# A change to a kernel

A Trainium2 kernel in raw Bass. Each change is traced through the code before it is run; then its result is given, and at the end why.

## The inputs

From the reference program:

~~~python
D_MODEL = 1024
BATCH = 1
SEQ = 512
DEPTH = 1
DEC_BATCH = 8
DEC_SEQ = 8
PAST_LEN = 4096
PAGE_SIZE = 128
N_HEADS = 8
HEAD_K = D_MODEL // N_HEADS
HEAD_V = D_MODEL // N_HEADS
QK_WIDTH = N_HEADS * HEAD_K
V_WIDTH = N_HEADS * HEAD_V
QKV_WIDTH = 2 * QK_WIDTH + V_WIDTH
SHORT_CONV = 4
CHUNK = 64
CONF_WIDTH = D_MODEL
CONF_KERNEL = 31
D_FF = 4 * D_MODEL
EPS = 1e-6
IN_WIDTH = QKV_WIDTH + 2 * N_HEADS + V_WIDTH + 2 * CONF_WIDTH + 2 * D_MODEL
kernel_name = 'hybrid_gdn_conformer_step'
_drawn_inputs = setup_inputs
def setup_inputs(seed: int = 0) -> dict:
    key = jax.random.key(seed)
    ks = jax.random.split(key, 24)
    nrm = jax.random.normal
    x_prompt = nrm(ks[0], (BATCH, SEQ, D_MODEL), jnp.float32)
    x_sample = nrm(ks[1], (DEC_BATCH, DEC_SEQ, D_MODEL), jnp.float32)
    state_delta = nrm(ks[2], (DEPTH, DEC_BATCH, N_HEADS, HEAD_K, HEAD_V), jnp.float32) * HEAD_K ** -0.5
    state_qkv_conv = nrm(ks[3], (DEPTH, DEC_BATCH, SHORT_CONV - 1, QKV_WIDTH), jnp.float32)
    state_conf_conv = nrm(ks[4], (DEPTH, DEC_BATCH, CONF_KERNEL - 1, CONF_WIDTH), jnp.float32)
    w_in = nrm(ks[5], (DEPTH, D_MODEL, IN_WIDTH), jnp.float32) * D_MODEL ** -0.5
    conv_qkv_w = nrm(ks[6], (DEPTH, SHORT_CONV, QKV_WIDTH), jnp.float32) * SHORT_CONV ** -0.5
    a_log = jnp.log(jax.random.uniform(ks[7], (DEPTH, N_HEADS), jnp.float32, 1.0, 16.0))
    dt = jnp.exp(jax.random.uniform(ks[8], (DEPTH, N_HEADS), jnp.float32, np.log(1e-3), np.log(1e-1)))
    dt_bias = dt + jnp.log(-jnp.expm1(-dt))
    delta_norm_g = 1.0 + 0.1 * nrm(ks[9], (DEPTH, HEAD_V), jnp.float32)
    conf_dw_w = nrm(ks[10], (DEPTH, CONF_KERNEL, CONF_WIDTH), jnp.float32) * CONF_KERNEL ** -0.5
    conf_dw_b = 0.02 * nrm(ks[11], (DEPTH, CONF_WIDTH), jnp.float32)
    conf_ln_g = 1.0 + 0.1 * nrm(ks[12], (DEPTH, CONF_WIDTH), jnp.float32)
    conf_ln_b = 0.02 * nrm(ks[13], (DEPTH, CONF_WIDTH), jnp.float32)
    w_out = nrm(ks[14], (DEPTH, D_MODEL, D_MODEL), jnp.float32) * D_MODEL ** -0.5
    g_pre_mix = 1.0 + 0.1 * nrm(ks[15], (DEPTH, D_MODEL), jnp.float32)
    g_post_mix = 1.0 + 0.1 * nrm(ks[16], (DEPTH, D_MODEL), jnp.float32)
    g_pre_ffn = 1.0 + 0.1 * nrm(ks[17], (DEPTH, D_MODEL), jnp.float32)
    g_post_ffn = 1.0 + 0.1 * nrm(ks[18], (DEPTH, D_MODEL), jnp.float32)
    w_up = nrm(ks[19], (DEPTH, D_MODEL, D_FF), jnp.float32) * D_MODEL ** -0.5
    w_down = nrm(ks[20], (DEPTH, D_FF, D_MODEL), jnp.float32) * D_FF ** -0.5
    return {'x_prompt': x_prompt, 'x_sample': x_sample,
            'state_delta': state_delta, 'state_qkv_conv': state_qkv_conv,
            'state_conf_conv': state_conf_conv,
            'w_in': w_in, 'conv_qkv_w': conv_qkv_w, 'a_log': a_log, 'dt_bias': dt_bias,
            'delta_norm_g': delta_norm_g, 'conf_dw_w': conf_dw_w, 'conf_dw_b': conf_dw_b,
            'conf_ln_g': conf_ln_g, 'conf_ln_b': conf_ln_b, 'w_out': w_out,
            'g_pre_mix': g_pre_mix, 'g_post_mix': g_post_mix, 'g_pre_ffn': g_pre_ffn,
            'g_post_ffn': g_post_ffn, 'w_up': w_up, 'w_down': w_down}
def setup_inputs(seed=0):
    import zlib
    import numpy as np
    out = dict(_drawn_inputs(seed))
    spreads = {}
    factors = {'conf_ln_b': 5.136}
    for name, (base, spread) in spreads.items():
        noise = np.random.default_rng([zlib.crc32(name.encode()), seed]).standard_normal(out[name].shape)
        drawn = base * np.exp(spread * noise) if base else spread * noise
        out[name] = jnp.asarray(drawn.astype(out[name].dtype))
    for name, factor in factors.items():
        out[name] = (out[name] * factor).astype(out[name].dtype)
    return out
~~~

## The kernel

This version passes the check below. Parts that the changes do not touch are left out, as marked.

~~~python
from contextlib import ExitStack
import numpy as np
import concourse.bass as bass
import concourse.mybir as mybir
F32 = mybir.dt.float32
F32R = mybir.dt.float32r
BF16 = mybir.dt.bfloat16
ACT = mybir.ActivationFunctionType
ALU = mybir.AluOpType
P = 128
D = 1024
H = 8
KB = D // P
# ... lines 14 to 16 left out
TOK = SEQ + SMP
HALF = TOK // 2
TILES = SEQ // P
QK_TAPS, CF_TAPS = 4, 31
EXT = SEQ + QK_TAPS - 1
EXS = LS + QK_TAPS - 1
GXT = SEQ + CF_TAPS - 1
GXS = LS + CF_TAPS - 1
EPS = 1e-6
BIG = 1e30
FFN_GROUPS = 4
# ... lines 28 to 34 stand in the diff
LEVELS_S = 3
Z, GA, GB, CA, CB, Q, K, V = range(8)
FIRST = {0: CA, 1: CB, 2: Q, 3: K, 4: V}
MIDDLE = {0: Q, 1: K, 2: V, 3: CA, 4: CB, 5: Z, 6: GA}
LAST = {0: Z, 1: GA, 2: GB, 3: GB, 4: GB, 5: GB, 6: GB, 7: GB, 8: GB, 9: GB}
# ... lines 40 to 46 left out
W_BUF = ((0, 1, 0, 1, 2), (0, 1, 0, 1, 0, 1, 2), (0, 1) * 5)
RAW_BACK, RAW_BACK_LAST = (3, 3, 3, 7, 4, 4, 4), (3, 3, 3, 7, 4, 4, 4, 4, 4, 4)
W_BACK, W_BACK_LAST = (3, 3, 2, 2, 2, 2, 7), (3, 3) + (2,) * 8
OUT_RAW = (18, 18, 18, 10)
OUT_BANKS = (2, 3, 0, 1)
# ... lines 52 to 59 stand in the diff
OFF, _o = {}, 0
for _n, _w in _LAYOUT:
    OFF[_n] = (_o, _o + _w)
    _o += _w
CONSTS = _o
WIDE = OFF["big"][0]
PARAMS = ["pre_mix", "post_mix", "pre_ffn", "post_ffn", "ln_g", "ln_b", "delta_g"]
TAPW = 3 * QK_TAPS + CF_TAPS + 1
HALO = 3 * NS * (QK_TAPS - 1) + NS * (CF_TAPS - 1)
def build(nc, x_t, w_all, w_log, log_par, consts, params, taps, halos, s_in,
          y_out, s_prompt, s_sample, qkv_rows, conf_rows):
    with ExitStack() as ctx:
        def sb(name, width, dt=F32):
            return ctx.enter_context(nc.sbuf_tensor(name, [P, width], dt))
        def sem(name):
            return ctx.enter_context(nc.semaphore(name))
        names = [("kn", TOK), ("qn", TOK), ("eg", TOK), ("dm", TOK), ("db", TOK), ("at", TOK),
# ... lines 77 to 82 left out
                 ("us", SMP), ("cs0", SMP), ("cs1", SMP), ("sig", TOK), ("zs", TOK)]
        work_at = -(-nc.sbuf_base // 32) * 32
# ... lines 85 to 91 left out
        xt = nc.alloc_sbuf_tensor_at("xt", [P, KB, TOK], F32, offset=work_at)
        f_hi = nc.alloc_sbuf_tensor_at("f_hi", [P, KB, TOK], F32R, offset=work_at + 4 * KB * TOK)
        f_lo = nc.alloc_sbuf_tensor_at("f_lo", [P, KB, TOK], F32R, offset=work_at + 8 * KB * TOK)
        f_tmp = nc.alloc_sbuf_tensor_at("f_tmp", [P, 4, TOK], F32, offset=work_at + 12 * KB * TOK)
        w_more = [nc.alloc_sbuf_tensor_at(f"w_more{i}", [P, 2, KB, P], F32R, offset=work_at + 4 * at_)
# ... lines 97 to 103 stand in the diff
        conf_at = -(-nc.sbuf_base // 32) * 32
        conf = blocks("conf")
        p_hi = nc.alloc_sbuf_tensor_at("p_hi", [P, KB, TOK], F32R, offset=conf_at)
        p_lo = nc.alloc_sbuf_tensor_at("p_lo", [P, KB, TOK], F32R, offset=gate_at)
        raw = ctx.enter_context(nc.sbuf_tensor("raw", [P, RING, KB, P], F32))
        w_hi = ctx.enter_context(nc.sbuf_tensor("w_hi", [P, 3, KB, P], F32R))
        w_lo = ctx.enter_context(nc.sbuf_tensor("w_lo", [P, 3, KB, P], F32R))
# ... lines 111 to 120 left out
        csum = sb("csum", TOK)
        ps = ctx.enter_context(nc.psum_tensor("ps", [P, 8, 512], F32))
        mask_at = sum(w for _, w in names[:[nm for nm, _ in names].index("u")])
        mask_in = work[:, mask_at:mask_at + CONSTS - WIDE]
        inv, log_rows = v["zs"], v["vt"][0:2 * H, 0:TOK]
        def con(nm, rows=P):
            a, b = OFF[nm]
            return cst[0:rows, a:b] if b <= WIDE else masks[0:rows, a - WIDE:b - WIDE]
# ... lines 129 to 134 left out
        def pcol(nm, k):
            a = PARAMS.index(nm) * KB + k
            return par[:, a:a + 1]
# ... lines 138 to 141 left out
        def g2(i):
            return ps[:, 4 + i:6 + i, 0:HALF]
        def two(ap):
            return ap.rearrange("p (a b) -> p a b", a=2)
# ... lines 146 to 157 left out
        def half_ps(h):
            return ps[:, h, 0:HALF]
# ... lines 160 to 178 left out
        G, GAM, EGAM, KOF, BETA = range(5)
# ... lines 180 to 186 left out
        y_stored = sem("y_stored")
        w_high, w_low, job_done = sem("w_high"), sem("w_low"), sem("job_done")
        act_read = sem("act_read")
        dve_read = sem("dve_read")
# ... lines 191 to 194 left out
        squares, sums, scale = sem("squares"), sem("sums"), sem("scale")
# ... lines 196 to 220 left out
        var_ps, xc_pair = sem("var_ps"), sem("xc_pair")
        ln_scale, ln_scaled, b_silu, b_gated = sem("ln_scale"), sem("ln_scaled"), sem("b_silu"), sem("b_gated")
        mixed = sem("mixed")
        y_sq, y_sum, ms_ps, ms_scale = sem("y_sq"), sem("y_sum"), sem("ms_ps"), sem("ms_scale")
# ... lines 225 to 231 stand in the diff
        def first(n):
            return isinstance(n, int) and n == 0
        def n_is(n, i):
            return isinstance(n, int) and n == i
# ... lines 236 to 254 left out
        def landed_out(m, off):
            return 16 * (2 * (m - 8) + OUT_RAW[(off + 2) % RING] + off // RING + 1)
        def w_buf(n, j):
            return W_BUF[0 if first(n) else 2 if last(n) else 1][j]
# ... lines 259 to 264 stand in the diff
            b = {0: 2, 3: 0, 4: 1}[off] if n_is(m, 8) else \
                (2, None, 0, 1)[off] if n_is(m, 9) and off < 4 else off % 2
            return w_hi[:, b], w_lo[:, b]
        def half_of(ap, h):
            return ap[:, h * HALF:(h + 1) * HALF]
        def out_ps(i):
            return half_ps(OUT_BANKS[i % 4])
        def lead_ps(j, h):
# ... lines 273 to 278 stand in the diff
            nm = ("c4", "extq", "extk", "extv", "qc", "kc", "vc", "gext")[k]
            return v[nm][:, 0:TOK]
        mid_sum, out_sum = sem("mid_sum"), sem("out_sum")
        o_log, f_square, tmi_ready = sem("o_log"), sem("f_square"), sem("tmi_ready")
        masks_landed, pair_sums = sem("masks_landed"), sem("pair_sums")
        y_ready_p, out_scaled_p = sem("y_ready_p"), sem("out_scaled_p")
        out_gained = sem("out_gained")
# ... lines 286 to 288 left out
        def _(sp):
            def proj_weights(n, j):
                at = base(n) + j
                if first(n):
                    if j == 4:
                        sp.wait_ge(w_high, 1)
                        sp.wait_ge(w_low, 1)
                else:
                    back = RAW_BACK_LAST[j] if last(n) else RAW_BACK[j]
                    sp.wait_ge(w_high, at - back + 1)
                    sp.wait_ge(w_low, at - back + 1)
# ... lines 300 to 302 left out
            def weights(m, off):
                j = 8 * m + off
                r = (off + 2) % RING
                sp.wait_ge(w_high, j - RING + 1)
                sp.wait_ge(w_low, j - RING + 1)
# ... lines 308 to 369 left out
            with sp.Fori(2, H) as n:
# ... lines 371 to 374 left out
            sp.wait_ge(head_out, H + 1)
            for h in range(2):
                sp.dma_start(xt[:, :, h * HALF:(h + 1) * HALF],
                             x_t[:, :, h * HALF:(h + 1) * HALF]).then_inc(x_again[h], 16)
# ... lines 379 to 391 stand in the diff
        @block.tensor
        def _(pe):
            mm = nc.tensor.matmul
            def segment(m, off, i, hi, lo, waits=None, free=()):
                if i == 0:
                    pe.wait_ge(w_high, 8 * m + off + 1)
                    pe.wait_ge(w_low, 8 * m + off + 1)
# ... lines 399 to 401 left out
                u, l_ = weight(m, off)
                for k in (2 * i, 2 * i + 1):
                    if waits:
                        pe.wait_ge(waits[0], waits[1] + k + 1)
                    for p3, (a, b) in enumerate(((u, hi), (l_, hi), (u, lo))):
                        for h in range(2):
                            r = mm(ps[:, 2 * w + h, 0:HALF], a[:, k],
                                   b[:, k, h * HALF:(h + 1) * HALF],
                                   start=k == 0 and p3 == 0, stop=k == KB - 1 and p3 == 2)
                if i == 3:
                    r.then_inc(job_done, 2)
            def dense(n, s):
                done = sum(spread(n)[:s])
                for i in range(done, done + spread(n)[s]):
                    j, r = divmod(i, PASS_MM)
                    if first(n):
                        j += 2
                    h, r = divmod(r, PASS_MM // 2)
                    k, p3 = divmod(r, 3)
                    at, w = base(n) + j, w_buf(n, j)
                    if r == 0:
                        if h == 0:
                            pe.wait_ge(w_high, at + 1)
                            pe.wait_ge(w_low, at + 1)
                        if last(n) and j == 8:
                            pe.wait_ge(ln_scaled, KB)
                        elif last(n) and j == 9:
                            pe.wait_ge(act_read, 2 * at - 3 + h)
                        else:
                            pe.wait_ge(act_read, 2 + h if first(n) and j == 2 else 2 * at - 1 + h)
# ... lines 432 to 436 left out
                    if r == PASS_MM // 2 - 1:
                        t.then_inc(job_done, 1)
            def half_mm(dst, m, off, h, k):
                u, l_ = weight(m, off)
# ... lines 441 to 444 left out
            def ones_half(dst, src):
                return mm(dst, con("ones"), src, start=True, stop=True)
            def ones_sum(dst, src, start=True, stop=True):
                for h in range(2):
                    r = mm(dst[:, h], con("ones"), src[:, h * HALF:(h + 1) * HALF],
                           start=start, stop=stop)
                return r
            def raw_job(j):
                pe.wait_ge(w_high, j + 1)
# ... lines 454 to 487 left out
            def phase(n):
                gdn, proj = not first(n), not last(n)
                segs = 0
                for s in range(32):
# ... lines 492 to 626 left out
                    if s == (30 if last(n) else 31):
                        pe.wait_ge(o_sq, n)
                        pe.wait_ge(o_read, 2 * n)
                        ones_sum(g2(2), v["gk"]).then_inc(o_sums, 1)
                    if last(n) and s == 13:
                        pe.wait_ge(csum_done, H + 1)
                        ones_sum(job_ps(1), csum).then_inc(mu_ps, 1)
# ... lines 634 to 644 left out
            def out_job(i, ks):
                h, j = divmod(i, H)
                if ks[0] == 0:
                    if h == 0:
                        pe.wait_ge(w_high, OUT_JOB0 + j + 1)
                        pe.wait_ge(w_low, OUT_JOB0 + j + 1)
                    pe.wait_ge(act_read, 125 + i)
# ... lines 652 to 655 left out
                if ks[-1] == KB - 1:
                    r.then_inc(job_done, 1)
# ... lines 658 to 661 left out
            for i in range(2, 2 * H):
                out_job(i, range(KB))
                if i == H:
                    pe.wait_ge(y_sum, H)
                    ones_half(half_ps(4), half_of(csum, 0)).then_inc(ms_ps, 1)
            def lead():
                for j in range(LEAD):
                    pe.wait_ge(w_high, FFN_JOB0 + j + 1)
                    pe.wait_ge(w_low, FFN_JOB0 + j + 1)
                    pe.wait_ge(act_read, 141 + j)
                    for k in range(KB):
# ... lines 673 to 675 left out
                        if j == 0 and k == 3:
                            pe.wait_ge(y_sum, 2 * H)
                            ones_half(half_ps(5), half_of(csum, 1)).then_inc(ms_ps, 1)
                    r.then_inc(job_done, 1)
                pe.wait_ge(act_read, 144)
                for k in range(KB):
                    pe.wait_ge(in_ready, 32 + k + 1)
                    for j in range(LEAD):
                        r = half_mm(lead_ps(j, 1), 9, j, 1, k)
                        if k == KB - 1:
                            r.then_inc(job_done, 1)
            def group(gr, tail=False):
                m = 2 * gr + 9
                if first(gr):
                    lead()
                for j in range(LEAD if first(gr) else 0, 8):
# ... lines 692 to 710 stand in the diff
            out = []
            for j in range(10 if last(n) else PER):
                if half_slot(n, j, 1) + 1 != s:
                    continue
                if last(n):
                    out += [(n, j + 2)] if j < 8 else []
                elif j < 4:
                    out.append((n, j + 2))
                elif j < 6:
# ... lines 720 to 738 left out
        def _(act):
            A = nc.scalar.activation
            def log_exp():
                act.preload_act_table_set("natural_log_exp_and_others")
            def proj_split(n, j):
                act.wait_ge(raw_landed[raw_slot(n, j)], landed(n, j))
                if first(n):
                    if j in (2, 3):
                        act.wait_ge(job_done, 2 * (j - 1))
                else:
                    act.wait_ge(job_done, 2 * (base(n) + j - w_back(n, j) + 1))
                nc.scalar.copy(w_hi[:, w_buf(n, j)], raw[:, raw_slot(n, j)]).then_inc(w_high, 1)
            OUT_FREE = {1: (var_ps, 1), 2: (ln_scale, 2), 3: (job_done, 126), 4: (job_done, 128), 5: (o_sums, H),
                        7: (states_stored, 32 * H)}
            LEAD_FREE = {0: (job_done, 137), 1: (head_out, H + 2), 2: (job_done, 140), 3: (job_done, 141)}
            def split(m, off):
                act.wait_ge(raw_landed[(off + 2) % RING], landed_out(m, off))
# ... lines 756 to 761 stand in the diff
                    act.wait_ge(job_done, 16 * m + 2 * off - 2)
                nc.scalar.copy(weight(m, off)[0], raw[:, (off + 2) % RING]).then_inc(w_high, 1)
            act.sem_inc(o_log, 1)
            act.wait_ge(par_landed, 16)
            for k in range(KB):
                if k % 2 == 0:
                    act.wait_ge(x_landed[k // 2], 16)
                A(p_hi[:, k], xt[:, k], ACT.Copy, scale=pcol("pre_mix", k)).then_inc(raw_high, 1)
# ... lines 770 to 772 left out
            for k in range(4):
                A(o_a[:, 2 * k:2 * k + 2], xt[:, 2 * k:2 * k + 2], ACT.Square).then_inc(squares, 1)
            proj_split(0, 2)
            log_exp()
            act.wait_ge(consts_landed, 16)
            act.wait_ge(sums, 1)
            A(two(inv), g2(0), ACT.Ln, scale=1.0 / D, bias=con("eps")).then_inc(scale, 1)
            act.wait_ge(scale, 1)
            A(inv, inv, ACT.Exp, scale=-0.5).then_inc(scale, 1)
            for k in range(KB):
                act.wait_ge(x_scaled, k + 1)
                A(in_hi[:, k], o_a[:, k], ACT.Copy, scale=pcol("pre_mix", k)).then_inc(high_ready, 1)
                if k == 4:
                    act.wait_ge(pair_read, 1)
                    act.sem_inc(act_read, 2)
                    act.wait_ge(pair_read, 2)
                    A(v["sig"], v["sig"], ACT.Sigmoid).then_inc(act_read, 2)
            def logits():
                sc = v["um"][:, 200:440]
                lp = g(3)[:, 0:80].rearrange("p (t c) -> p t c", t=5)
                log_exp()
                act.wait_ge(log_landed, 32)
                A(sc[:, 160:168], lpar[:, H:2 * H], ACT.Exp)
# ... lines 796 to 800 left out
                A(sc[:, 80:120], sc[:, 40:80], ACT.Exp, scale=-1.0).then_inc(log_act, 1)
                act.wait_ge(log_act, 3)
                A(sc[:, 120:160], sc[:, 80:120], ACT.Ln, bias=1.0).then_inc(log_act, 1)
            def decay_exps():
                act.wait_ge(log_dve, 5)
                A(cols[:, 80:120], g(2)[:, 0:40], ACT.Exp).then_inc(cols_ready, 1)
                A(cols[:, 120:160], g(2)[:, 64:104], ACT.Exp).then_inc(cols_ready, 1)
# ... lines 808 to 811 left out
            def square_k(n):
                act.wait_ge(act_conv, 3 * n + 2)
                A(v["vt"][:, 0:TOK], v["kc"], ACT.Square).then_inc(kq_sq, 1)
            def square_q():
                A(v["gk"][:, 0:TOK], v["qc"], ACT.Square).then_inc(kq_sq, 1)
            def half_read(n, pos, j, h):
                src, at = dense_ps(n, pos, h), slice(h * HALF, (h + 1) * HALF)
                if j == Z:
                    A(v["zs"][:, at], src, ACT.Silu).then_inc(act_read, 1)
                if j == GA or j == CB:
                    A(v["sig"][:, at], src, ACT.Sigmoid).then_inc(act_read, 1)
# ... lines 823 to 835 left out
            def phase(n):
                gdn = not first(n)
                for s in range(33):
# ... lines 839 to 863 left out
                    if gdn and s == (11 if last(n) else 19):
# ... lines 865 to 868 left out
                        A(dst[:, SEQ:TOK], v["c31"][:, SEQ:TOK], ACT.Identity,
                          bias=ct[:, CF_TAPS:CF_TAPS + 1]).then_inc(conf_ready, 1)
# ... lines 871 to 921 left out
                    if s in (22, 24, 26, 28):
                        c = (s - 22) // 2
                        act.wait_ge(u_ps, TILES * n - 3 + c)
                        A(tile(v["u"], c), g(1)[:, 0:P], ACT.Copy,
                          scale=hc[:, 5 * BETA + c:5 * BETA + c + 1]).then_inc(u_ready, 1)
                    if last(n) and s in (24, 26):
                        for k in range(2 * s - 48, 2 * s - 44):
                            act.wait_ge(ln_scaled, k + 1)
                            A(conf[:, k], conf[:, k], ACT.Silu, scale=pcol("ln_g", k),
                              bias=pcol("ln_b", k)).then_inc(b_silu, 1)
                    if s == 25:
                        act.wait_ge(us_ps, n)
                        A(smw(v["u"]), g(2)[0:SMP, 0:P], ACT.Copy,
                          scale=hc[0:SMP, 5 * BETA + 4:5 * BETA + 5]).then_inc(us_ready, 1)
# ... lines 936 to 964 left out
            def o_factor(h):
                A(half_of(v["vc"], h), g2(2)[:, h], ACT.Ln, scale=1.0 / P, bias=con("eps")).then_inc(o_log, 1)
                act.wait_ge(o_log, H + 1 + h)
                A(g2(2)[:, h], half_of(v["vc"], h), ACT.Exp, scale=-0.5).then_inc(o_scale, 1)
            def mid_factor(h):
                act.wait_ge(ms_ps, h + 1)
                A(half_of(o_a[:, 7], h), half_ps(4 + h), ACT.Ln, scale=1.0 / D,
                  bias=con("eps")).then_inc(ms_scale, 1)
                act.wait_ge(ms_scale, 2 * h + 1)
                A(half_ps(4 + h), half_of(o_a[:, 7], h), ACT.Exp, scale=-0.5).then_inc(ms_scale, 1)
            def mid_high(k, h):
                act.wait_ge(mid_ready, 8 * h + k + 1)
                A(half_of(in_hi[:, k], h), half_of(conf[:, k], h), ACT.Copy,
                  scale=pcol("pre_ffn", k)).then_inc(high_ready, 1)
            def out_read(i):
                h, j = divmod(i, H)
                act.wait_ge(job_done, 129 + i)
                if i >= 4:
                    act.wait_ge(y_sum, i - 3)
                A(y_square(i), out_ps(i), ACT.Square).then_inc(y_sq, 1)
                A(half_of(gate[:, j], h), out_ps(i), ACT.Copy, scale=pcol("post_mix", j)).then_inc(act_read, 1)
            act.wait_ge(job_done, 127)
# ... lines 987 to 993 left out
            split(8, 3)
            o_factor(1)
            act.wait_ge(job_done, 128)
            half_read(H, 9, GB, 1)
            split(8, 4)
            log_exp()
            for i in range(H):
                for k in range(2 * i, min(2 * i + 2, KB)):
                    mixed_high(k, 1)
                if i < 3:
                    split(8, 5 + i)
# ... lines 1005 to 1007 left out
            for i in range(H + 1, 2 * H):
                if i in (H + 1, H + 2, H + 4, H + 5):
                    split(9, {H + 1: 0, H + 2: 1, H + 4: 2, H + 5: 3}[i])
# ... lines 1011 to 1014 left out
            def lead_relu(j, h):
                act.wait_ge(job_done, 145 + 3 * h + j)
                A(half_of(relu_at(0, j), h), lead_ps(j, h), ACT.Relu).then_inc(act_read, 1)
            for k in range(KB):
                mid_high(k, 1)
                if k in (0, 3, 5):
                    lead_relu((0, 3, 5).index(k), 0)
            for j in range(LEAD):
                lead_relu(j, 1)
                act.wait_ge(act_read, 148 + j)
                A(f_hi[:, j], relu_at(0, j), ACT.Square).then_inc(f_high, 1)
            def group(gr, tail=False):
                m = 2 * gr + 9
# ... lines 1028 to 1034 stand in the diff
                    act.wait_ge(act_read, 16 * gr + 2 * (73 + j))
                    A(f_hi[:, j], f_tmp[:, j % 2], ACT.Square).then_inc(f_high, 1)
# ... lines 1037 to 1071 stand in the diff
            def tt(out, a, b, op):
                return ve.tensor_tensor(out, a, b, op)
            def stt(out, a, s_, b, op0, op1):
                return ve.scalar_tensor_tensor(out=out, in0=a, scalar=s_, in1=b, op0=op0, op1=op1)
            for e in EXTS:
                ve.memset(e[:, 0:QK_TAPS - 1], 0.0)
            ve.memset(v["gext"][:, 0:CF_TAPS - 1], 0.0)
            ve.memset(csum[:], 0.0).then_inc(csum_done, 1)
# ... lines 1080 to 1083 left out
            def split_first(j):
                dve.wait_ge(w_high, j + 1)
                tt(w_lo[:, j], raw[:, raw_slot(0, j)], w_hi[:, j].bitcast(F32), ALU.subtract).then_inc(w_low_first, 1)
            dve.wait_ge(par_landed, 16)
            for k in range(KB):
                dve.wait_ge(raw_high, k + 1)
                stt(p_lo[:, k], xt[:, k], pcol("pre_mix", k), p_hi[:, k].bitcast(F32),
# ... lines 1091 to 1097 left out
            for k in range(0, KB, 2):
                dve.wait_ge(squares, k // 2 + 1)
                tt(o_a[:, k], o_a[:, k], o_a[:, k + 1], ALU.add).then_inc(pair_sums, 1)
                if k % 4:
                    dve.wait_ge(pair_sums, k // 2 + 1)
                    tt(o_a[:, k - 2], o_a[:, k - 2], o_a[:, k], ALU.add).then_inc(quad_sums, 1)
            dve.wait_ge(masks_landed, 16)
            ve.tensor_copy(masks[:], mask_in)
            dve.wait_ge(scale, 2)
            for k in range(KB + 1):
                if k < KB:
                    tt(o_a[:, k], xt[:, k], inv, ALU.mult).then_inc(x_scaled, 1)
# ... lines 1110 to 1113 left out
                if k == 3:
                    for j, dst in enumerate((v["c4"], v["sig"])):
                        dve.wait_ge(job_done, 2 * j + 2)
                        tt(two(dst), job_ps(j), two(inv), ALU.mult).then_inc(pair_read, 1)
                if k == 6:
                    dve.wait_ge(log_raw, 1)
                    tt(two(log_rows), g2(2)[0:2 * H], two(inv[0:2 * H]), ALU.mult).then_inc(log_scaled, 1)
# ... lines 1121 to 1123 left out
            def logits():
# ... lines 1125 to 1128 left out
                tt(r3(sc[:, 0:40]), lp[:, :, H:2 * H], lpar[:, 0:H].unsqueeze(1).to_broadcast([P, 5, H]),
                   ALU.add).then_inc(log_dve, 1)
# ... lines 1131 to 1318 left out
            def phase(n):
                gdn = not first(n)
                if gdn:
                    if isinstance(n, int):
                        src = cols[:].rearrange("p (a h) -> p a h", h=H)[:, :, n - 1:n]
                    else:
                        src = cols[:].rearrange("p (a h) -> p a h", h=H)[:, :, bass.ds(n - 1, 1)]
# ... lines 1326 to 1368 left out
            def last_head(h):
                o, t_ = half_of(o_a[:, H - 1], h), half_of(v["sig"], h)
                dve.wait_ge(o_scale, H + h)
                tt(t_, o, g2(2)[:, h], ALU.mult).then_inc(o_scaled, 1)
                dve.wait_ge(o_scaled, H + h)
                dve.wait_ge(zs_ready, H + 1)
                stt(o, t_, pcol("delta_g", 0), half_of(v["zs"], h), ALU.mult, ALU.mult).then_inc(head_out, 1)
# ... lines 1376 to 1378 left out
                tt(c_, c_, o, ALU.add).then_inc(mixed, 1)
            def y_add(i):
# ... lines 1381 to 1384 left out
                if j == 0:
                    ve.tensor_copy(half_ps(6), y_square(i)).then_inc(y_sum, 1)
                else:
                    tt(half_of(csum, h) if j == H - 1 else half_ps(6), half_ps(6), y_square(i),
                       ALU.add).then_inc(y_sum, 1)
            def mid(k, h):
                if k == 0:
                    dve.wait_ge(ms_scale, 2 * h + 2)
                    dve.wait_ge(x_again[h], 16)
                    dve.wait_ge(act_read, 136 + 8 * h)
                if k or h:
                    dve.wait_ge(mid_ready, 8 * h + k)
                tt(half_ps(7), half_of(gate[:, k], h), half_ps(4 + h), ALU.mult).then_inc(y_scaled, 1)
                dve.wait_ge(y_scaled, 8 * h + k + 1)
                tt(half_of(conf[:, k], h), half_ps(7), half_of(xt[:, k], h), ALU.add).then_inc(mid_ready, 1)
            def mid_low(k, h):
                dve.wait_ge(high_ready, 24 + 8 * h + k + 1)
                stt(half_of(in_lo[:, k], h), half_of(conf[:, k], h), pcol("pre_ffn", k),
                    half_of(in_hi[:, k], h).bitcast(F32), ALU.mult, ALU.subtract).then_inc(in_ready, 1)
# ... lines 1404 to 1423 left out
            for i in range(H + 5, 2 * H):
                y_add(i)
            for k in range(KB):
                mid(k, 1)
# ... lines 1428 to 1434 stand in the diff
                    dve.wait_ge(f_square, 8 * gr + 3 + j)
                    dve.wait_ge(f_high, 8 * gr + 1 + j)
                    tt(f_lo[:, j], f_tmp[:, 2 + j % 2], f_hi[:, j].bitcast(F32),
                       ALU.subtract).then_inc(f_ready, 1)
                    if first(gr) and j == LEAD:
                        dve.wait_ge(y_sum, 2 * H)
# ... lines 1441 to 1463 stand in the diff
            def tt(out, a, b, op):
                return gp.tensor_tensor(out, a, b, op)
            def proj_split(n, j):
                pool.wait_ge(w_high, base(n) + j + 1)
                w = w_buf(n, j)
                tt(w_lo[:, w], raw[:, raw_slot(n, j)], w_hi[:, w].bitcast(F32), ALU.subtract).then_inc(w_low, 1)
            def split(m, off):
                pool.wait_ge(w_high, 8 * m + off + 1)
                hi, lo = weight(m, off)
                tt(lo, raw[:, (off + 2) % RING], hi.bitcast(F32), ALU.subtract).then_inc(w_low, 1)
            def gate_b(k, h=None):
                pool.wait_ge(b_silu, k + 1)
                pool.wait_ge(act_read, 2 * (base(H) + 2 + k) + (1 + h if h is not None else 2))
                c_, g_ = (conf[:, k], gate[:, k]) if h is None else (half_of(conf[:, k], h), half_of(gate[:, k], h))
                tt(c_, c_, g_, ALU.mult).then_inc(b_gated, 1)
            pool.wait_ge(w_low_first, 2)
            pool.sem_inc(w_low, 2)
# ... lines 1481 to 1483 left out
            def level(n, l):
# ... lines 1485 to 1489 left out
                if l == STEPS:
                    r = tt(pr(v["db"]), pr(v["at"]), bc(con("strict")), ALU.mult)
# ... lines 1492 to 1496 left out
            def phase(n):
                gdn, proj = not first(n), not last(n)
                if gdn:
                    pool.wait_ge(hc_ready, n)
                    tt(pr(v["dm"]), bc(con("tri")), hcol(G), ALU.mult)
                    tt(sm(v["dm"]), con("tri_s", SMP), hcol_s(G, SMP), ALU.mult).then_inc(gtri_ready, 1)
                    tt(pr(v["qk"]), bc(con("big")), hcol(GAM), ALU.add)
                    tt(sm(v["qk"]), con("big_s", SMP), hcol_s(GAM, SMP), ALU.add).then_inc(gm_ready, 1)
                for s in range(33):
# ... lines 1506 to 1511 left out
                    if j == GA:
                        pool.wait_ge(act_read, 2 * (base(n) + pos) + 2)
                        tt(v["zs"], v["zs"], v["sig"], ALU.mult).then_inc(zs_ready, 1)
# ... lines 1515 to 1560 left out
                    if gdn and s == (12 if last(n) else 20):
                        pool.wait_ge(conf_ready, n)
                        if isinstance(n, int):
                            src = conf[:, n - 1]
                        else:
                            src = conf[:, bass.ds(n - 1, 1)].rearrange("p a b -> p (a b)")
                        pool.wait_ge(csum_done, n)
                        tt(csum[:], csum[:], src, ALU.add).then_inc(csum_done, 1)
# ... lines 1569 to 1573 left out
                    if s == 6:
                        pool.wait_ge(c1_ready, n)
                        tt(pr(u_r), bc(con("ident")), pr(c_r[0].bitcast(F32)), ALU.subtract)
                        tt(v["us"][0:SMP], con("ident", SMP)[:, 0:SMP], c_s[0][0:SMP], ALU.subtract).then_inc(u0_ready, 1)
# ... lines 1578 to 1584 left out
                    if s == 19:
                        pool.wait_ge(t_ready, LEVELS * n)
                        tt(pr(v["um"]), pr(t_r.bitcast(F32)), bc(con("ident")), ALU.subtract).then_inc(tmi_ready, 1)
                    if s == 22:
                        pool.wait_ge(kd_ready, 2 * n)
                        tt(v["um"][:, 0:NS * SMP].rearrange("p (q t) -> p q t", q=NS),
                           sm(v["kn"], P).unsqueeze(1).to_broadcast([P, NS, SMP]),
                           con("colm").rearrange("p (q t) -> p q t", q=NS), ALU.mult).then_inc(kdm_ready, 1)
                    if s == 26:
                        pool.wait_ge(us_ready, n)
                        tt(v["um"][0:SMP, :].rearrange("p (q c) -> p q c", q=NS),
                           smw(v["u"]).unsqueeze(1).to_broadcast([SMP, NS, P]),
                           con("rowm", SMP).unsqueeze(2).to_broadcast([SMP, NS, P]),
# ... lines 1598 to 1614 left out
            with pool.Fori(2, H) as n:
                phase(n)
            phase(H)
            pool.wait_ge(in_ready, 8 + KB - 1)
            split(8, 3)
            gate_b(7, 1)
            for off in range(4, 10):
                split(8, off) if off < 8 else split(9, off - 8)
# ... lines 1623 to 1658 stand in the diff
    same = a // LS == b // LS
    out = np.zeros((P, CONSTS), np.float32)
    def put(nm, value, at=0):
        o = OFF[nm][0] + at
        out[:value.shape[0], o:o + value.shape[1]] = value
# ... lines 1664 to 1681 left out
    put("eps", np.full((P, 1), EPS))
    put("eps128", np.full((P, 1), P * EPS))
# ... lines 1684 to 1715 left out
    for gr in range(FFN_GROUPS):
# ... lines 1717 to 1747 left out
    y, sp, ss, qr, cr = (np.asarray(res[k + "_out"]) for k, _ in _OUTS)
# ... lines 1749 to 1755 left out
~~~

## The check

Each version is built for the chip and then run in the instruction-level simulator with its race detector on. The run must end, and the outputs must be finite and agree with the reference within bounds. A version can fail by a data race, a semaphore race, a deadlock, NaN or inf, wrong values, a read of memory that it has not written, or a refusal by the build. The simulator fills memory that was never written with NaN and refuses most reads of bytes that still belong to an earlier tile.

## Change 1, to the kernel above

~~~diff
--- before.py
+++ after.py
@@ -28,7 +28,7 @@
 PROJ_JOBS = 8 * H
 OUT_JOB0 = PROJ_JOBS
 FFN_JOB0 = PROJ_JOBS + H
-JOBS = FFN_JOB0 + FFN_GROUPS * 2 * H
+LAST_M = 8 + 2 * FFN_GROUPS
 RING = 4
 LEVELS = 7
 STEPS = LEVELS + 1
@@ -52,8 +52,8 @@
 LEAD_BANKS = ((2, 3, 0), (1, 4, 6))
 MORE_AT = (11328, 14080, 4608, 6656, 8704, 16128)
 LEAD = 3
-POOL_BLOCKS = (0, 1, 2)
-STORE_ORDER = (3, 4, 0, 5, 6, 1, 7, 2)
+POOL_BLOCKS = (0, 1)
+STORE_ORDER = (range(8), (2, 3, 0, 4, 5, 1, 6, 7))
 _LAYOUT = [("ident", P), ("ones", P), ("tri", P), ("suf", P), ("tri_s", SMP), ("suf_s", SMP),
            ("eps", 1), ("eps128", 1), ("big", P), ("big_s", SMP), ("lvl", LEVELS * P),
            ("lvl_s", LEVELS_S * SMP), ("strict", P), ("colm", NS * SMP), ("rowm", NS)]
@@ -97,7 +97,10 @@
                   for i, at_ in enumerate(MORE_AT)]
         def blocks(name, dt=F32):
             return ctx.enter_context(nc.sbuf_tensor(name, [P, KB, TOK], dt))
+        in_at = -(-nc.sbuf_base // 32) * 32
         in_hi, in_lo = blocks("in_hi", F32R), blocks("in_lo", F32R)
+        w_last = [nc.alloc_sbuf_tensor_at(f"w_last{i}", [P, 2, KB, P], F32R, offset=in_at + 8 * KB * P * i)
+                  for i in range(4)]
         o_a = blocks("o_a")
         gate_at = -(-nc.sbuf_base // 32) * 32
         gate = blocks("gate")
@@ -225,7 +228,7 @@
         y_scaled, mid_ready = sem("y_scaled"), sem("mid_ready")
         mid_sq, ms2_ps, ms2_log = sem("mid_sq"), sem("ms2_ps"), sem("ms2_log")
         f_ready, f_high = sem("f_ready"), sem("f_high")
-        out_sq, ms3_ps, var3, ms3_log = sem("out_sq"), sem("ms3_ps"), sem("var3"), sem("ms3_log")
+        out_sq, ms3_ps, ms3_log = sem("out_sq"), sem("ms3_ps"), sem("ms3_log")
         expo, out_scale, out_scaled, y_ready = sem("expo"), sem("out_scale"), sem("out_scaled"), sem("y_ready")
         def last(n):
             return isinstance(n, int) and n == H
@@ -259,6 +262,13 @@
         def w_back(n, j):
             return W_BACK_LAST[j] if last(n) else W_BACK[j]
         def weight(m, off):
+            if n_is(m, LAST_M) and off >= 4:
+                return w_last[off - 4][:, 0], w_last[off - 4][:, 1]
+            if n_is(m, LAST_M) and off == 1:
+                return w_more[5][:, 0], w_more[5][:, 1]
+            if n_is(m, LAST_M):
+                b = (2, None, 0, 1)[off]
+                return w_hi[:, b], w_lo[:, b]
             if n_is(m, 8) and off in (1, 2, 5, 6, 7) or n_is(m, 9) and off == 1:
                 t_ = w_more[(None, 0, 1, None, None, 2, 3, 4)[off] if n_is(m, 8) else 5]
                 return t_[:, 0], t_[:, 1]
@@ -273,6 +283,8 @@
             return half_ps(LEAD_BANKS[h][j])
         def y_square(i):
             return o_a[:, i % 4, 0:HALF]
+        def out_square(i):
+            return gate[:, (0, 2, 6, 7)[i % 4], 0:HALF]
         def relu_at(gr, j):
             return o_a[:, 6] if first(gr) and j == 2 else f_tmp[:, j % 2]
         def xc_squares(k):
@@ -379,13 +391,14 @@
             with sp.Fori(9, 9 + 2 * FFN_GROUPS) as m:
                 for off in range(8):
                     weights(m, off)
-            for k in STORE_ORDER:
-                if k in POOL_BLOCKS:
-                    sp.wait_ge(y_ready_p, POOL_BLOCKS.index(k) + 1)
-                else:
-                    sp.wait_ge(y_ready, k + 1 - len(POOL_BLOCKS))
-                sp.dma_start(y_out[:, k], o_a[:, k]).then_inc(y_stored, 16)
-            sp.wait_ge(y_stored, 16 * KB)
+            for h in range(2):
+                for i, k in enumerate(STORE_ORDER[h]):
+                    if h and k in POOL_BLOCKS:
+                        sp.wait_ge(y_ready_p, POOL_BLOCKS.index(k) + 1)
+                    else:
+                        sp.wait_ge(y_ready, KB + k - len(POOL_BLOCKS) + 1 if h else k + 1)
+                    sp.dma_start(half_of(y_out[:, k], h), half_of(o_a[:, k], h)).then_inc(y_stored, 16)
+            sp.wait_ge(y_stored, 32 * KB)
             sp.wait_ge(crows_stored, 16 * H)
             sp.wait_ge(qrows_stored, 16 * H)
             sp.wait_ge(states_stored, 32 * H)
@@ -692,19 +705,43 @@
                     free = [(dve_read, 8 * gr + 7 + j)] if j < 2 else [(act_read, 16 * gr + 2 * (72 + j - 1))]
                     for i in range(4):
                         segment(m, j, i, in_hi, in_lo, free=free)
+                if tail:
+                    return
                 for j in range(8):
                     free = [(act_read, 16 * gr + 2 * (79 + j))] if j < 2 else [(dve_read, 8 * gr + 8 + j - 1)]
                     for i in range(4):
                         segment(m + 1, j, i, f_hi, f_lo, waits=(f_ready, 8 * gr) if j == 0 else None, free=free)
-                    if tail and j == 0:
-                        pe.wait_ge(mid_sum, 8)
-                        ones_sum(g2(0), csum).then_inc(ms2_ps, 1)
+            def down_job(i):
+                h, j = divmod(i, H)
+                u, l_ = weight(LAST_M, j)
+                if h == 0:
+                    pe.wait_ge(w_high, 8 * LAST_M + j + 1)
+                    pe.wait_ge(w_low, 8 * LAST_M + j + 1)
+                if i < 4:
+                    pe.wait_ge(act_read, 206 + i // 2 * 2)
+                else:
+                    pe.wait_ge(dve_read, 8 * FFN_GROUPS + i - 3)
+                for k in range(KB):
+                    if i == 0:
+                        pe.wait_ge(f_ready, 8 * FFN_GROUPS - 7 + k)
+                    for p3, (a, b) in enumerate(((u, f_hi), (l_, f_hi), (u, f_lo))):
+                        r = mm(half_ps(i % 4), a[:, k], half_of(b[:, k], h), start=k == 0 and p3 == 0,
+                               stop=k == KB - 1 and p3 == 2)
+                r.then_inc(job_done, 1)
             group(0)
             with pe.Fori(1, FFN_GROUPS - 1) as gr:
                 group(gr)
             group(FFN_GROUPS - 1, tail=True)
-            pe.wait_ge(out_sum, 8)
-            ones_sum(g2(2), gate[:, 5]).then_inc(ms3_ps, 1)
+            for i in range(2 * H):
+                down_job(i)
+                if i == 1:
+                    pe.wait_ge(mid_sum, 8)
+                    ones_sum(g2(0), csum).then_inc(ms2_ps, 1)
+                if i == H:
+                    pe.wait_ge(out_sum, H)
+                    ones_half(half_ps(4), half_of(gate[:, 5], 0)).then_inc(ms3_ps, 1)
+            pe.wait_ge(out_sum, 2 * H)
+            ones_half(half_ps(5), half_of(gate[:, 5], 1)).then_inc(ms3_ps, 1)
         def splits(n, s):
             if first(n):
                 return {20: [(0, 3)], 22: [(0, 4)], 24: [(1, 0)], 28: [(1, 1)]}.get(s, [])
@@ -756,6 +793,8 @@
                 if n_is(m, 8):
                     if off in OUT_FREE:
                         act.wait_ge(OUT_FREE[off][0], OUT_FREE[off][1])
+                elif n_is(m, LAST_M):
+                    act.wait_ge(job_done, (252, 252, 254, 256, 256, 256, 256, 256)[off])
                 elif n_is(m, 9) and off in LEAD_FREE:
                     act.wait_ge(LEAD_FREE[off][0], LEAD_FREE[off][1])
                 else:
@@ -1028,7 +1067,12 @@
                 for j in range(LEAD if first(gr) else 0, 8):
                     if first(gr) and j == LEAD:
                         split(m, 4)
-                    split(m, j + 2)
+                    if tail and j >= 6:
+                        split(LAST_M, 2 * j - 12)
+                        if j == 6:
+                            split(LAST_M, 1)
+                    else:
+                        split(m, j + 2)
                     act.wait_ge(job_done, 32 * gr + 2 * (73 + j))
                     act.wait_ge(f_square, 8 * gr + j + 1)
                     A(two(f_tmp[:, j % 2]), job_ps(j % 2), ACT.Relu).then_inc(act_read, 2)
@@ -1037,35 +1081,39 @@
                     if tail:
                         if j >= 2:
                             act.wait_ge(mid_sum, j - 1)
-                        A(v[("sig", "zs")[j % 2]], conf[:, j], ACT.Square).then_inc(mid_sq, 1)
+                        A(gate[:, 6 + j % 2], conf[:, j], ACT.Square).then_inc(mid_sq, 1)
+                if tail:
+                    return
                 for j in range(8):
-                    if not (tail and j >= 6):
-                        split(m + 1, j + 2)
-                    if tail and j == 2:
-                        log_exp()
-                        act.wait_ge(ms2_ps, 1)
-                        A(two(gate[:, 1]), g2(0), ACT.Ln, scale=1.0 / D, bias=con("eps")).then_inc(ms2_log, 1)
-                        act.wait_ge(ms2_log, 1)
-                        A(gate[:, 2], gate[:, 1], ACT.Exp, scale=-2.0).then_inc(ms2_log, 1)
-                    if tail:
-                        act.wait_ge(dve_read, 8 * gr + 9 + j)
-                        if j >= 2:
-                            act.wait_ge(out_sum, j - 1)
-                        else:
-                            act.wait_ge(mid_sum, 7 + j)
-                        A(v[("sig", "zs")[j % 2]], o_a[:, j], ACT.Square).then_inc(out_sq, 1)
-                        if j in POOL_BLOCKS:
-                            act.wait_ge(out_sq, j + 1)
-                            A(o_a[:, j], o_a[:, j], ACT.Copy, scale=pcol("post_ffn", j)).then_inc(out_gained, 1)
+                    split(m + 1, j + 2)
             group(0)
             with act.Fori(1, FFN_GROUPS - 1) as gr:
                 group(gr)
             group(FFN_GROUPS - 1, tail=True)
-            log_exp()
-            act.wait_ge(var3, 1)
-            A(gate[:, 3], gate[:, 3], ACT.Ln, scale=1.0 / D, bias=con("eps")).then_inc(ms3_log, 1)
-            act.wait_ge(expo, 1)
-            A(gate[:, 4], gate[:, 4], ACT.Exp, scale=-1.0).then_inc(out_scale, 1)
+            def out_factor(h):
+                act.wait_ge(ms3_ps, h + 1)
+                A(half_of(gate[:, 3], h), half_ps(4 + h), ACT.Ln, scale=1.0 / D).then_inc(ms3_log, 1)
+                act.wait_ge(ms3_log, h + 1)
+                A(half_ps(4 + h), half_of(gate[:, 3], h), ACT.Exp, scale=-0.5).then_inc(out_scale, 1)
+            for i in range(2 * H):
+                h, j = divmod(i, H)
+                if i < 5:
+                    split(LAST_M, 3 + i)
+                if i == 2:
+                    act.wait_ge(ms2_ps, 1)
+                    A(two(gate[:, 1]), g2(0), ACT.Square, scale=1.0 / D, bias=con("eps")).then_inc(ms2_log, 1)
+                    log_exp()
+                act.wait_ge(dve_read, 8 * FFN_GROUPS + i + 1)
+                act.wait_ge(out_sum, i - 3) if i >= 4 else act.wait_ge(mid_sum, 8)
+                A(out_square(i), half_of(o_a[:, j], h), ACT.Square).then_inc(out_sq, 1)
+                if h and j in POOL_BLOCKS:
+                    act.wait_ge(out_sq, i + 1)
+                    A(half_of(o_a[:, j], 1), half_of(o_a[:, j], 1), ACT.Copy,
+                      scale=pcol("post_ffn", j)).then_inc(out_gained, 1)
+                if i == H:
+                    out_factor(0)
+            out_factor(1)
+            A(half_of(gate[:, 4], 1), half_of(gate[:, 3], 1), ACT.Exp, scale=-0.5).then_inc(expo, 1)
         @block.vector
         def _(dve):
             ve = nc.vector
@@ -1428,7 +1476,7 @@
                 if k:
                     mid_low(k - 1, 1)
             mid_low(KB - 1, 1)
-            def group(gr):
+            def group(gr, tail=False):
                 for j in range(8):
                     dve.wait_ge(act_read, 148 + j if first(gr) and j < LEAD else 16 * gr + 2 * (73 + j))
                     tt(f_tmp[:, 2 + j % 2], relu_at(gr, j), relu_at(gr, j), ALU.mult).then_inc(f_square, 1)
@@ -1441,23 +1489,50 @@
                         for k in range(KB):
                             ve.memset(o_a[:, k], 0.0).then_inc(dve_read, 1)
                         dve.wait_ge(dve_read, KB)
+                if tail:
+                    return
                 for j in range(8):
                     dve.wait_ge(job_done, 32 * gr + 2 * (81 + j))
                     tt(two(o_a[:, j]), two(o_a[:, j]), job_ps(j % 2), ALU.add).then_inc(dve_read, 1)
             group(0)
-            with dve.Fori(1, FFN_GROUPS) as gr:
+            with dve.Fori(1, FFN_GROUPS - 1) as gr:
                 group(gr)
-            dve.wait_ge(ms2_log, 2)
-            dve.wait_ge(ms3_ps, 1)
-            tt(two(gate[:, 3]), g2(2), two(gate[:, 2]), ALU.mult).then_inc(var3, 1)
-            dve.wait_ge(ms3_log, 1)
-            stt(gate[:, 4], gate[:, 3], 0.5, gate[:, 1], ALU.mult, ALU.add).then_inc(expo, 1)
-            dve.wait_ge(out_scale, 1)
-            for i, k in enumerate(range(len(POOL_BLOCKS), KB)):
-                tt(o_a[:, k], o_a[:, k], gate[:, 4], ALU.mult).then_inc(out_scaled, 1)
-                dve.wait_ge(out_scaled, i + 1)
-                stt(o_a[:, k], o_a[:, k], pcol("post_ffn", k), conf[:, k], ALU.mult,
+            group(FFN_GROUPS - 1, tail=True)
+            def out_add(i):
+                h, j = divmod(i, H)
+                o = half_of(o_a[:, j], h)
+                dve.wait_ge(job_done, 257 + i)
+                tt(o, o, half_ps(i % 4), ALU.add).then_inc(dve_read, 1)
+            def square_add(i):
+                h, j = divmod(i, H)
+                dve.wait_ge(out_sq, i + 1)
+                if i:
+                    dve.wait_ge(out_sum, i)
+                if j == 0:
+                    dve.wait_ge(ms2_log, 1)
+                    stt(half_ps(6), half_of(gate[:, 1], h), EPS * D / P, out_square(i), ALU.mult,
+                        ALU.add).then_inc(out_sum, 1)
+                else:
+                    tt(half_of(gate[:, 5], h) if j == H - 1 else half_ps(6), half_ps(6), out_square(i),
+                       ALU.add).then_inc(out_sum, 1)
+            def out_block(k, h):
+                o = half_of(o_a[:, k], h)
+                done = k if h == 0 else KB + k - len(POOL_BLOCKS)
+                dve.wait_ge(out_scale, h + 1)
+                if done:
+                    dve.wait_ge(y_ready, done)
+                tt(half_ps(7), o, half_ps(4 + h), ALU.mult).then_inc(out_scaled, 1)
+                dve.wait_ge(out_scaled, done + 1)
+                stt(o, half_ps(7), pcol("post_ffn", k), half_of(conf[:, k], h), ALU.mult,
                     ALU.add).then_inc(y_ready, 1)
+            for i in range(2 * H):
+                out_add(i)
+                for k in {H + 1: (0,), H + 2: (1, 2), H + 3: (3, 4), H + 4: (5, 6), H + 5: (7,)}.get(i, ()):
+                    out_block(k, 0)
+                for q in {0: (), 1: (), 2: (), 3: range(4)}.get(i, (i,)):
+                    square_add(q)
+            for k in range(len(POOL_BLOCKS), KB):
+                out_block(k, 1)
         @block.gpsimd
         def _(pool):
             gp = nc.gpsimd
@@ -1623,36 +1698,37 @@
             def group(gr, tail=False):
                 m = 2 * gr + 9
                 for j in range(8):
-                    split(m, j + 2)
+                    if tail and j >= 6:
+                        split(LAST_M, 2 * j - 12)
+                        if j == 6:
+                            split(LAST_M, 1)
+                    else:
+                        split(m, j + 2)
                     if tail:
                         pool.wait_ge(mid_sq, j + 1)
-                        src = v[("sig", "zs")[j % 2]]
+                        src = gate[:, 6 + j % 2]
                         if j:
                             pool.wait_ge(mid_sum, j)
                             tt(csum[:], csum[:], src, ALU.add).then_inc(mid_sum, 1)
                         else:
                             gp.tensor_copy(csum[:], src).then_inc(mid_sum, 1)
+                if tail:
+                    return
                 for j in range(8):
-                    if not (tail and j >= 6):
-                        split(m + 1, j + 2)
-                    if tail:
-                        pool.wait_ge(out_sq, j + 1)
-                        src = v[("sig", "zs")[j % 2]]
-                        if j:
-                            pool.wait_ge(out_sum, j)
-                            tt(gate[:, 5], gate[:, 5], src, ALU.add).then_inc(out_sum, 1)
-                        else:
-                            gp.tensor_copy(gate[:, 5], src).then_inc(out_sum, 1)
+                    split(m + 1, j + 2)
             group(0)
             with pool.Fori(1, FFN_GROUPS - 1) as gr:
                 group(gr)
             group(FFN_GROUPS - 1, tail=True)
-            pool.wait_ge(out_scale, 1)
+            for off in range(3, 8):
+                split(LAST_M, off)
+            pool.wait_ge(expo, 1)
             pool.wait_ge(out_gained, len(POOL_BLOCKS))
             for i, k in enumerate(POOL_BLOCKS):
-                tt(o_a[:, k], o_a[:, k], gate[:, 4], ALU.mult).then_inc(out_scaled_p, 1)
+                o = half_of(o_a[:, k], 1)
+                tt(o, o, half_of(gate[:, 4], 1), ALU.mult).then_inc(out_scaled_p, 1)
                 pool.wait_ge(out_scaled_p, i + 1)
-                tt(o_a[:, k], o_a[:, k], conf[:, k], ALU.add).then_inc(y_ready_p, 1)
+                tt(o, o, half_of(conf[:, k], 1), ALU.add).then_inc(y_ready_p, 1)
 def shape_constants():
     i, j = np.indices((P, P))
     a, b = np.indices((SMP, SMP))
~~~

### Trace

1. Diff, hunk by hunk.
- `LAST_M = 8 + 2 * 4 = 16` replaces `JOBS`.
- `POOL_BLOCKS` becomes (0, 1), and `STORE_ORDER` becomes two orders.
- `w_last[0..3]` overlay `in_hi`/`in_lo`.
- `var3` goes.
- `weight` gets homes for m=16. `out_square` uses gate blocks 0, 2, 6, 7.
- SP stores half blocks.
- PE replaces the last down group with 16 one-bank `down_job`s, `ms2_ps`, and two `ms3_ps`.
- ACT gets new `job_done` waits for m=16, squares in gate, and `out_factor`.
- DVE gets `out_add`, `square_add`, `out_block`.
- Pool loses the output sums and finishes half 1 of blocks 0 and 1.

2. Overlay size. TOK = 576 and HALF = 288. `in_hi` is 8·576·4 = 18432 bytes, so the pair is 36864. Each `w_last` is 2·8·128·4 = 8192 bytes at stride `8 * KB * P` = 8192, ending at 32768. That stays inside the pair and off `o_a`.

3. Which `job_done` value ends the readers of `in_hi`/`in_lo`? The relu wait `32 * gr + 2 * (73 + j)` at gr=3 gives 242 for j=0, 252 for j=5, 254 for j=6, 256 for j=7. Offsets 4 to 7 wait for 256, when the last up job has finished. PE matmuls complete in program order, so one increment on the last one covers all.

4. Other homes.
- Offset 0 uses `w_hi[2]`; middle groups use `off % 2`, so its last reader was (9,0).
- Offset 1 uses `w_more[5]` at 16128·4 = 64512 bytes; `f_tmp` ends at 12·8·576 + 4·576·4 = 64512, so they touch without overlap. Its last weight was (9,1). The middle squares formerly in `v["sig"]`/`v["zs"]` have left the work area for gate 6 and 7.
- Offset 2 uses `w_hi[0]`, last read by (15,6), done at 254, its wait.
- Offset 3 uses `w_hi[1]`, last read by (15,7), done at 256.

All eight homes are distinct, so the h=1 pass may reread them without waiting again. Pool's low halves follow `w_high`, hence the same waits.

5. Split order and ring. Tail ACT splits (15,2..7), then (16,0) and (16,1) at j=6, (16,2) at j=7, and (16,3..7) at i=0..4. Pool uses the same order. `landed_out(16,0)` adds 16·(16+OUT_RAW+0+1), equal to the former (15,8) form's 16·(14+OUT_RAW+2+1), with raw slot 2 in both. SP's load of (16,7) waits for 132, which the split of (16,3) reaches. No cycle arises there.

6. PSUM banks of the down jobs. `act_read` reaches 194+2j at gr=3: 206 after relu 6 (banks 0,1), 208 after relu 7 (banks 2,3). Jobs 0,1 wait for 206 and jobs 2,3 for 208. `dve_read` is 8 from the memsets plus 24 from three groups, 32. Job 4 waits for 32+4-3 = 33, which is `out_add(0)` reading bank 0; job 15 waits for 44, `out_add(11)`, bank 3. `f_ready` at k is 25+k, matching 24 previous increments.

7. Could `out_add(0)` read `o_a[0]` before DVE's gr=2 write landed? The up job j=1 at gr=3 waits for `dve_read` 8·3+7+1 = 32, and `job_done` 257 comes later on PE. The read is ordered through PE.

8. Square slots. gate 6 and 7 feed Pool's `csum`; ACT waits for `mid_sum` j-1 before reuse, and `out_square(0..3)` waits for 8. For i=4, `out_sum` 1 means `square_add(0)` has read slot 0; for i=15, 12 means `square_add(11)`. Gate 1, 3, 4 and 5 have no live middle data, since `mid` finished before PE's group 0 could finish on `in_ready`.

9. Liveness at the start. PE jobs 0..2 need weights already split. After job 1 PE waits for `mid_sum` 8, which Pool reaches before its split of offset 3. ACT at i=2 then gets `ms2_ps`. DVE does `out_add` 0..3 before any square; job 3 needs (16,3), split at ACT i=0 and by Pool after its sums. `square_add(0)` then needs `ms2_log` 1, present after ACT i=2. At i=4 ACT needs `out_sum` 1 and `dve_read` 37; PE job 4 needs offset 4, split at i=1. This closes without a cycle.

10. Liveness in the middle. After job 8 PE waits for `out_sum` 8, from `square_add(7)` at DVE i=7, before `out_add(8)`. ACT i=8 squares and runs `out_factor(0)`. DVE i=9 performs `out_add(9)`, then `out_block(0,0)` on `out_scale` 1, which needs nothing from `square_add(9)`. At the end `out_sum` 16 leads to `ms3_ps` 2, `out_scale` 2 and `expo` 1.

11. Banks 4 to 7. ACT reads banks 4,5 with Square; PE's next write to bank 4 waits for `out_sum` 8, whose first increment needed `ms2_log`. ACT then rewrites bank 4 after `ms3_ps`; DVE reads it after `out_scale`. PE's later write goes to bank 5 only. Banks 6 and 7 are DVE's here; the `out_sum` and `y_ready`/`out_scaled` waits separate its own dependent instructions. The Trainium skill's PSUM page makes two engines on one bank and quadrant a collision, and none overlap here.

12. Operand rules. Each DVE instruction has at most one PSUM tensor input: `tt(half_ps(7), o, half_ps(4), ...)`, `tt(half_ps(6), half_ps(6), square)`, and `stt` with gate and square both in SBUF. PSUM outputs are fp32. Pool touches SBUF only.

13. Arithmetic. Old result: exp(-(0.5·ln(S3·(m+eps)^-2/D+eps)+ln(m+eps))) = 1/sqrt(S3/D + eps(m+eps)²). New: gate 1 holds (m+eps)²; each of 128 partitions adds EPS·D/P times it, so the ones sum adds EPS·D times it, then Ln with 1/D and Exp with -0.5. Both agree, for each half, because `j == 0` seeds both i=0 and i=8.

14. Output counts. For h=1, k=2 gives `done` 8, waiting for `out_scaled` 9, and SP waits for `y_ready` 9; k=7 gives 14. Pool blocks take `out_gained` 2 and `expo` 1, which follows the Ln through `ms3_log` 2. ACT's in-place gain waits for `out_sq` i+1, so its square has read the data. Stores total 16·16 = 256 = `32 * KB`. Halves are disjoint bytes in `o_a` and `y_out`.

15. Removed items. Every printed wait on `var3` disappeared, and printed code has no use of `JOBS`. Unprinted lines cannot be checked for it. DVE's Fori now ends at 3 like the others, and the tail runs once.

16. Weighing. No fault was found. The riskiest access is ACT writing `w_last` over `in_hi`/`in_lo`; `act.wait_ge(job_done, (252, 252, 254, 256, 256, 256, 256, 256)[off])` closes it. The version is expected to pass.

Verdict before the run: it passes the check (chance of passing: 88 in 100).

### Result

The version passed the check. It also gave the right result on a Trainium2 chip.

## Why change 1 passed

A near version failed with a data race:

~~~text
PsumBankConflict: PSUM bank conflict (core 0): DVE READ(ps) and the earlier Activation READ(ps) both use PSUM bank 5, partitions 0-31, and nothing orders them: the earlier instruction is Activation instruction #830 and engine DVE is only synchronized with Activation instructions through #829.
Prior Instruction I-7109 : ACT Activation wait:S[out_scale]>=2 out=[dt.float32@gate_set+2592:[[4608, 128], [1, 288]]] in=[dt.float32@ps_set+2560:[[4096, 128], [1, 288]], 0, 1, 0] func=ActivationFunctionType.Copy  update:S[expo]++1
[cut]
~~~

From that version to this one:

~~~diff
--- before.py
+++ after.py
@@ -1114,6 +1114,5 @@
                     out_factor(0)
             out_factor(1)
-            act.wait_ge(out_scale, 2)
-            A(half_of(gate[:, 4], 1), half_ps(5), ACT.Copy).then_inc(expo, 1)
+            A(half_of(gate[:, 4], 1), half_of(gate[:, 3], 1), ACT.Exp, scale=-0.5).then_inc(expo, 1)
         @block.vector
         def _(dve):
~~~

The easiest place to break was the last ACT instruction, which makes a second copy of the half 1 factor in `gate[:, 4]` for Pool, since GpSimd cannot access PSUM. `out_factor(1)` writes that factor to `half_ps(5)` and brings `out_scale` to 2. From then on DVE may run `out_block(k, 1)`, whose `tt(half_ps(7), o, half_ps(4 + h), ALU.mult)` reads bank 5.

The near version made the copy with `A(half_of(gate[:, 4], 1), half_ps(5), ACT.Copy)` behind the same `out_scale` 2. The message names that instruction, waiting for `out_scale` at 2, as Activation #830, with DVE ordered only through #829. The DVE read is likely the first `out_block(k, 1)`. Two reads suffice: the message refuses them, and the PSUM skill page counts reads against reads as a collision on one bank and quadrant.

Here the line is `A(half_of(gate[:, 4], 1), half_of(gate[:, 3], 1), ACT.Exp, scale=-0.5)`. It recomputes the same Exp from the logarithm in SBUF and leaves PSUM alone. The logarithm is complete, because `out_factor(1)` has already waited for `ms3_log` 2. ACT's write of bank 5 comes before `out_scale` 2, and its earlier work on bank 5 does not meet DVE's half 0 reads of bank 4.

The trace in hindsight. Steps 11 and 14 decided it, but only in part. Step 11 lists ACT's early read of banks 4 and 5 and its rewrite of bank 4, then states "none overlap". It never sets the last ACT instruction against DVE's bank 5 reads after `out_scale` 2. Step 14 supplies the ordering of the SBUF source, `ms3_log` 2, without saying why SBUF matters. Step 16 named `w_last` as the riskiest access; its guard of 256 holds, but the near run broke elsewhere. The simulator pass settles the doubts about homes, waits and stores for the checker, and the chip run gave right results. Step 15 left unprinted uses of `JOBS` and `var3` open; the build and run settle them.

To carry over. When one semaphore value releases another engine to read a PSUM bank, check that the producing engine does not touch that bank again afterwards, not even to read it, unless something orders the two engines' accesses. If a second engine's copy is needed in SBUF, check that its source is SBUF data already waited for, or that its read of the PSUM bank is ordered against the other engine's.
